# A change to a kernel

A Trainium2 kernel in raw Bass. Each change is traced through the code before it is run; then its result is given, and at the end why.

## The inputs

From the reference program:

~~~python
D_MODEL = 2048
BATCH = 1
SEQ = 256
DEPTH = 2
N_META = 16
N_A = DEPTH // 2
N_B = DEPTH - N_A
HG_KDIM = 128
HG_HEADS = D_MODEL // HG_KDIM
HG_FDIM = HG_HEADS * HG_KDIM
HG_VDIM = D_MODEL // HG_HEADS
CHUNK = 64
FOX_HEADS = 16
FOX_HDIM = D_MODEL // FOX_HEADS
Q_BLOCK = 128
EPS = 1e-6
MASK_VALUE = -1e30
DEPTH_2 = 1
D_MIX = D_MODEL
CONV_CH = D_MIX // 2
HEAD_DIM = 64
N_Q_HEADS = (D_MIX - CONV_CH) // HEAD_DIM
N_KV_HEADS = 2
GQA_GROUP = N_Q_HEADS // N_KV_HEADS
ATTN_CH = N_Q_HEADS * HEAD_DIM
KV_CH = N_KV_HEADS * HEAD_DIM
IN_COLS = 2 * CONV_CH + ATTN_CH + 2 * KV_CH
CONV_K = 31
WINDOW = 128
BLOCK = 128
ROT_DIM = HEAD_DIM // 4
ROPE_THETA = 500000.0
N_KEYS = 128
N_EXPERTS = N_KEYS * N_KEYS
PEER_HEADS = 8
PEER_KEY_DIM = 256
PEER_HALF = PEER_KEY_DIM // 2
PEER_TOPK = 16
PEER_CHUNK = 128
_drawn_inputs = setup_inputs
def setup_inputs(seed=0):
    out = dict(first_inputs(seed))
    for name, value in second_inputs(seed + 1).items():
        if name != "x":
            out[name + "_2"] = value
    return out
def setup_inputs(seed=0):
    import zlib
    import numpy as np
    out = dict(_drawn_inputs(seed))
    spreads = {}
    factors = {'gamma_lb': 3.989,
     'a_out_norm': 2.921,
     'kv_norm': 5.494,
     'fox_b_f': 3.08,
     'fox_k_norm': 7.097,
     'b_norm': 5.394,
     'b_q_norm': 7.122,
     'norm1_g_2': 9.299,
     'conv_ln_g_2': 28.96,
     'conv_ln_b_2': 30.04,
     'q_norm_g_2': 31.841,
     'k_norm_g_2': 32.836,
     'attn_sinks_2': 57.656,
     'norm2_g_2': 21.488,
     'b_in_2': 8.0,
     'conv_dw_b_2': 8.0}
    for name, (base, spread) in spreads.items():
        noise = np.random.default_rng([zlib.crc32(name.encode()), seed]).standard_normal(out[name].shape)
        drawn = base * np.exp(spread * noise) if base else spread * noise
        out[name] = __import__('jax').numpy.asarray(drawn.astype(out[name].dtype))
    for name, factor in factors.items():
        out[name] = (out[name] * factor).astype(out[name].dtype)
    return out
~~~

## The kernel

This version passes the check below. Parts that the changes do not touch are left out, as marked.

~~~python
from contextlib import ExitStack
import numpy as np
import concourse.bass as bass
from concourse import mybir
ALU = mybir.AluOpType
ACT = mybir.ActivationFunctionType
F32 = mybir.dt.float32
F32R = mybir.dt.float32r
BF16 = mybir.dt.bfloat16
U32 = mybir.dt.uint32
I32 = mybir.dt.int32
AX_X = mybir.AxisListType.X
P = 128
D = 2048
KT = D // P
META = 16
SEQ = 256
L = META + SEQ
HEADS = 16
EPS = 1e-6
NEG = -1e30
CH = 64
NCH = SEQ // CH
MID = CH // 2 - 1
# ... lines 25 to 74 left out
MASK_H = 2 * P + META
TAB_H = MASK_H + L
MASK_F = 2 * META + 3 * P
MASK_S = 3 * P
TAB_S = MASK_S + 2 * P
def constants():
# ... lines 81 to 98 left out
    reset[META::CH] = 0.0
# ... lines 100 to 108 left out
    m[:, MASK_H:TAB_H] = reset
    m[:, TAB_H + MASK_F + MASK_S:-P] = rot
    m[:, -P:] = r[:, None] // HD == r[None, :] // HD
    same = r[:, None] // CH == r[None, :] // CH
    m[:, 0:2 * P] = np.tile(same & (r[:, None] <= r[None, :]), (1, 2))
    m[:META, 2 * P:MASK_H] = r[:META, None] <= r[None, :META]
    k1, k2 = np.arange(META + P)[None, :], np.arange(L)[None, :]
    f = m[:, TAB_H:TAB_H + MASK_F]
    f[:, :META + P] = np.where(k1 <= META + r[:, None], 0.0, NEG)
    f[:, META + P:] = np.where(k2 <= META + P + r[:, None], 0.0, NEG)
# ... lines 119 to 125 left out
def static(v):
    return isinstance(v, int)
def need(eng, sem, value):
    if not static(value) or value > 0:
        eng.wait_ge(sem, value)
def within(i, n):
    return not static(i) or 0 <= i < n
class Chain:
    def __init__(self, eng, sem):
        self.eng, self.sem, self.base, self.n = eng, sem, 0, 0
# ... lines 136 to 160 left out
    def next(self):
        t = Tile.__new__(Tile)
        t.k = T_CONV if static(self.n) and self.n == T_WOUT - 1 else self.k + 1
        t.q = (self.q + 1) % 4
        t.m = self.m + (self.q == 3)
        t.n = self.n + 1
        return t
def build(nc, hT_in, params_in, consts_in, masks_in, pos_in, keys_in, w_in, u_in, v_in, out):
    with ExitStack() as ctx:
        def sem(name):
            return ctx.enter_context(nc.semaphore(name))
        def tensor(stack, name, shape, dt=F32, **kw):
            return stack.enter_context(nc.sbuf_tensor(name, shape, dt, **kw))
# ... lines 174 to 197 left out
        bank = [ctx.enter_context(nc.psum_tensor(f"bank{i}", [P, 512], F32)) for i in range(4)]
        bank_pair = [ctx.enter_context(nc.psum_tensor(f"banks{i}", [P, 2, 512], F32)) for i in (4, 6)]
        bank += [pair[:, i, :] for pair in bank_pair for i in range(2)]
        g = Named()
        with ExitStack() as st:
            (g.qr, g.fr, g.vr, g.zr, g.qs, g.fg, g.kk, g.zs, g.sq_q, g.sq_f, g.sq_z, g.logf, g.cum, g.dmid, g.dlast,
             g.e_mid, g.e_nmid, g.e_cum, g.e_last, g.qi, g.ki, g.qe, g.ks, g.osq, g.lnv, g.rn, g.on, g.mm) = (
                tensor(st, "g_" + name, [P, L]) for name in ("qr", "fr", "vr", "zr", "qs", "fg", "kk", "zs", "sq_q",
                                                             "sq_f", "sq_z", "logf", "cum", "dmid", "dlast", "e_mid",
                                                             "e_nmid", "e_cum", "e_last", "qi", "ki", "qe", "ks",
# ... lines 208 to 213 stand in the diff
            g.oml = tensor(st, "g_oml", [P, KT])
            g.tmp = tensor(st, "g_tmp", [P, 4, KT])
            g.mask = tensor(st, "g_mask", [P, TAB_H])
        f = Named()
        with ExitStack() as st:
            f.kT = tensor(st, "f_kT", [P, HEADS, L])
            f.vT = tensor(st, "f_vT", [P, HEADS, L])
            f.LF = tensor(st, "f_LF", [P, SEQ])
            f.LA = tensor(st, "f_LA", [P, SEQ], BF16)
# ... lines 223 to 227 left out
            with ExitStack() as s2:
                (f.kr, f.ksq, f.lnv, f.rn) = (
                    tensor(s2, "fk_" + name, [P, L]) for name in ("kr", "ksq", "lnv", "rn"))
                (f.fx, f.fa, f.fl, f.fF, f.ones) = (
                    tensor(s2, "ff_" + name, [HEADS, L]) for name in ("fx", "fa", "fl", "fF", "ones"))
                f.part = tensor(s2, "ff_part", [HEADS, 2, L], BF16)
            with ExitStack() as s2:
                (f.qr, f.qn, f.zr, f.zz, f.mm) = (
                    tensor(s2, "fq_" + name, [P, SEQ]) for name in ("qr", "qn", "zr", "zz", "mm"))
                f.qsq, f.zsig, f.qrn = sq2[:, 0, 0:SEQ], sq2[:, 1, 0:SEQ], root[:, 0:SEQ]
                f.vs = tensor(s2, "f_vs", [P, L])
# ... lines 239 to 245 stand in the diff
             c.half, c.cos, c.sin, c.rstd, c.ksq, c.krn) = (
                tensor(st, "c_" + name, [P, SEQ]) for name in ("gr", "ar", "sg", "kr", "vr", "v1", "k1",
                                                               "qr", "q1", "qsq", "qrn", "qn", "qf", "t1",
                                                               "half", "cos", "sin", "rstd", "ksq", "krn"))
            c.hc = tensor(st, "c_hc", [P, SEQ + TAPS - 1])
            c.acc = tensor(st, "c_acc", [P, SEQ])
            c.acc1 = tensor(st, "c_acc1", [P, SEQ])
            c.side = tensor(st, "c_side", [P, 8, SEQ])
            c.kn = tensor(st, "c_kn", [P, SEQ])
# ... lines 255 to 272 left out
        with ExitStack() as st:
# ... lines 274 to 276 left out
            with ExitStack() as s2:
                e.coef_lo = tensor(s2, "e_coef_lo", [P, 2, SEQ], F32R)
            with ExitStack() as s2:
                e.act = tensor(s2, "e_act", [P, N_ACT, SEQ])
# ... lines 281 to 304 left out
        def par(name, j=0, n=1, rows=P):
            at = PARAMS[name][0]
            return params[0:rows, bass.ds(at + j, n)]
        def con(name, rows=P):
            at, n = CONSTS[name]
            return consts[0:rows, at:at + n]
        token_at = {nc.scalar: 0, nc.vector: 0, nc.gpsimd: 0}
        def lone(eng):
            token_at[eng] = (token_at[eng] + 1) % 8
            k = 8 * list(token_at).index(eng) + token_at[eng]
            if eng is nc.scalar:
                eng.activation(token[:, k:k + 1], con("one"), ACT.Copy)
# ... lines 317 to 324 left out
        def at3(t, j, cols=slice(None)):
            return t[:, bass.ds(j, 1), cols]
# ... lines 327 to 347 left out
        preset = sem("preset")
        ones_set = sem("ones_set")
        cols_all, cols_q = slice(0, L), slice(META, L)
        block = ctx.enter_context(nc.Block())
        def split_hi(act, t):
            act.wait_ge(w_loaded[t.q], 16 * t.m + 16)
            for half in range(2):
                need(act, halves_done, 2 * t.n + half - 3 if not static(t.n) or t.n not in RESUMED else 2 * T_CONV)
                act.activation(whi[:, (2 * t.q + half) % 4, :], raw[:, t.q, half * 1024:(half + 1) * 1024],
                               ACT.Copy).then_inc(w_hi_done, 1)
        def split_lo(eng, t, half):
            eng.wait_ge(w_hi_done, 2 * t.k + half + 1)
            slot, at = (2 * t.q + half) % 4, slice(half * 1024, (half + 1) * 1024)
            eng.tensor_tensor(wlo[:, t.q, at], raw[:, t.q, at], whi[:, slot, :].bitcast(F32),
                              ALU.subtract).then_inc(w_lo_done[half], 1)
        def project(te, t, x, cols, skipped=0, ps=None, halves=(0, 1)):
            n = cols.stop - cols.start
            need(te, evacuated, t.n - 1 - skipped)
            ps = bank[t.q % 2][:, 0:n] if ps is None else ps
            for half in halves:
# ... lines 368 to 371 left out
                for k in range(8):
                    kk = half * 8 + k
                    hi, lo = whi[:, slot, k * P:(k + 1) * P], wlo[:, t.q, kk * P:(kk + 1) * P]
                    te.matmul(ps, hi, x[0][:, kk, cols], start=(kk == 0), stop=False)
                    te.matmul(ps, hi, x[1][:, kk, cols], start=False, stop=False)
                    last = te.matmul(ps, lo, x[0][:, kk, cols], start=False, stop=(kk == KT - 1))
                last.then_inc(halves_done, 1)
        RESUMED = (T_WOUT, T_WOUT + 1)
        def project_fp32(te, t, x, n, pieces=range(KT)):
# ... lines 381 to 421 left out
        def out_tensor(te, ch, spec):
            base, x, cols, _, _, _ = spec
            n = cols.stop - cols.start
            if base not in FIRST:
                te.wait_ge(x_split, SPLITS[base])
            def body(i):
                for s in range(4):
# ... lines 429 to 432 left out
                    else:
                        project(te, Tile(base, i, s), x, slice(0, n))
# ... lines 435 to 444 left out
        def out_scalar(act, ch, spec):
            base, _, cols, gain, y, _ = spec
            n = cols.stop - cols.start
            def body(i):
                for s in range(4):
                    j, t = out_steps(base, i, s)
                    if splits_next(base, j) and not split_before(base, j):
                        split_hi(act, t.next())
                    if within(j - 1, KT):
                        act.wait_ge(evacuated, t.n)
                        lone(act)
                        if base == T_BOUT:
                            act.activation(at3(y, j - 1), at3(hT, j - 1, cols), ACT.Copy, scale=par(gain, j - 1))\
                                .then_inc(xn1_done, 1)
                        else:
                            act.activation(at3(y[0], j - 1, slice(0, n)), at3(hT, j - 1, cols), ACT.Copy,
# ... lines 461 to 463 left out
                        act.activation(one3(sq2[:, (s - 1) % 2, 0:n]), at3(hT, j - 1, cols), ACT.Square)\
# ... lines 465 to 473 left out
        def out_vector(ve, ch, spec, halves):
            base, _, cols, gain, y, nroot = spec
            n = cols.stop - cols.start
            def body(i):
                for s in range(4):
                    j, t = out_steps(base, i, s)
                    if within(j - 1, KT):
                        ve.wait_ge(halves_done, 2 * t.n)
                        ve.tensor_tensor(at3(hT, j - 1, cols), one3(bank[(t.q + 3) % 4 % 2][:, 0:n]),
                                         at3(hT, j - 1, cols), ALU.add).then_inc(evacuated, 1)
# ... lines 484 to 486 left out
                    if within(j - 1, KT) and base != T_BOUT:
                        ve.wait_ge(x_hi_done, SPLITS[base] + j)
                        ve.scalar_tensor_tensor(at3(y[1], j - 1, slice(0, n)), at3(hT, j - 1, cols),
                                                par(gain, j - 1), at3(y[0], j - 1, slice(0, n)).bitcast(F32),
# ... lines 491 to 506 left out
        def out_pool(po, ch, spec, halves):
            base = spec[0]
            def body(i):
                for s in range(4):
                    if splits_next(base, 4 * i + s) and not split_before(base, 4 * i + s):
                        for half in halves:
                            split_lo(po, Tile(base, i, s).next(), half)
            ch.run(body, 0, 3, 1)
        masks_f, masks_c, masks_r = sem("masks_f"), sem("masks_c"), sem("masks_r")
        gates_done = sem("gates_done")
        fg_done = sem("fg_done")
        logf_done = sem("logf_done")
        cum_done = sem("cum_done")
        exps_done = sem("exps_done")
        factors_done = sem("factors_done")
        vT_done = sem("vT_done")
        v_done = sem("v_done")
        kT_done = sem("kT_done")
        kst_done = sem("kst_done")
# ... lines 526 to 532 stand in the diff
        osum_done = sem("osum_done")
        orn_done = sem("orn_done")
        m_done = sem("m_done")
# ... lines 536 to 546 stand in the diff
            def squares(k):
                for kk in range(4):
                    last = te.matmul(SUM[:, 0:L], con("ones"), sqi[:, 4 * k + kk, :], start=(k + kk == 0),
                                     stop=(k + kk == 6))
                return last
            def first_tile(t):
                te.wait_ge(first_sq, 1)
                squares(0)
                te.wait_ge(x_split, 8)
                project(te, t, xa, cols_all, halves=(0,))
                te.wait_ge(first_sq, 2)
                squares(1)
                te.wait_ge(x_split, SPLITS[T_HGRN])
                project(te, t, xa, cols_all, halves=(1,))
                te.wait_ge(sq_done, 2)
                squares(2)
                te.wait_ge(sq_done, 4)
                squares(3).then_inc(sum_done, 1)
            def body(h):
                t = [Tile(T_HGRN, h, s) for s in range(4)]
                p = h - 1
                if static(h) and h == 0:
# ... lines 569 to 574 stand in the diff
                    for n, cs in enumerate(tok):
                        te.transpose(B_VT[:, n * P:(n + 1) * P], g.vr[:, cs], con("ident"))
                    te.transpose(B_VT[0:META, 2 * P:3 * P], g.vr[:, 0:META], con("ident")).then_inc(vT_done, 1)
                if within(h, HEADS):
                    project(te, t[1], xa, cols_all)
                if static(h) and h == HEADS:
                    out_piece(te, T_AOUT, 0, range(0, 14))
                if within(p, HEADS):
                    te.wait_ge(factors_done, h)
                    need(te, kst_done, p)
                    te.transpose(B_KT[:, 0:P], g.ks[:, tok[0]], con("ident"))
                    te.transpose(B_KT[0:CH, P:2 * P], g.ks[:, META + P:META + P + CH], con("ident"))
                    te.transpose(B_KT[0:META, 2 * P:3 * P], g.ks[:, 0:META], con("ident")).then_inc(kT_done, 1)
# ... lines 588 to 594 stand in the diff
                    te.matmul(SUM[:, 0:L], con("ones"), g.osq[:], start=True, stop=True).then_inc(osum_done, 1)
                if within(h, HEADS):
                    project(te, t[2], xa, cols_all)
                if static(h) and h == HEADS:
                    out_piece(te, T_AOUT, 1, range(0, 6))
                if static(h) and h == HEADS + 1:
                    out_piece(te, T_AOUT, 1, range(10, 14))
                if within(p, HEADS):
                    te.wait_ge(kst_done, h)
                    te.wait_ge(v_done, h)
# ... lines 605 to 633 stand in the diff
            for k in range(4):
                act.wait_ge(hT_loaded[k], 16)
                for kk in range(4 * k, 4 * k + 4):
                    act.activation(xa[0][:, kk, :], hT[:, kk, :], ACT.Copy, scale=par("a_norm", kk))\
                        .then_inc(x_hi_done, 1)
                if k == 1:
                    split_hi(act, Tile(T_HGRN, 0, 0))
            for k in range(2, 4):
                act.activation(sqi[:, 4 * k:4 * k + 4, :], hT[:, 4 * k:4 * k + 4, :], ACT.Square)\
                    .then_inc(sq_done, 2)
            split_hi(act, Tile(T_HGRN, 0, 1))
            act.wait_ge(preset, 2)
# ... lines 646 to 649 left out
            def body(h):
                t = [Tile(T_HGRN, h, s) for s in range(4)]
                p = h - 1
                if within(h, HEADS) and not (static(h) and h == 0):
                    split_hi(act, t[0].next())
                if within(p, HEADS):
                    act.wait_ge(evacuated, 4 * p + 4)
                    act.activation(g.sq_f[:], g.fr[:], ACT.Sigmoid).then_inc(gates_done, 1)
                    act.activation(g.sq_q[:], g.qr[:], ACT.Sigmoid)
# ... lines 659 to 672 stand in the diff
                    act.activation(g.e_nmid[:], g.dmid[:], ACT.Exp, scale=-1.0)
                    act.activation(g.e_cum[:], g.cum[:], ACT.Exp)
                    act.activation(g.e_last[:], g.dlast[:], ACT.Exp, scale=-1.0).then_inc(exps_done, 1)
                if within(h, HEADS):
                    split_hi(act, t[2].next())
                if static(h) and h == HEADS:
                    split_hi(act, Tile(T_AOUT, 0, 1))
                if within(p, HEADS):
                    act.wait_ge(kT_done, h)
                    act.activation(g.kst[:, 0, :], B_KT[:, 0:P], ACT.Copy)
                    act.activation(g.kst[0:CH, 1, :], B_KT[0:CH, P:2 * P], ACT.Copy)
                    act.activation(g.kst[0:META, 2, :], B_KT[0:META, 2 * P:3 * P], ACT.Copy).then_inc(kst_done, 1)
                if within(h - 2, HEADS):
                    act.wait_ge(osum_done, h - 1)
                    ch.link(act.activation(g.lnv[:], SUM[:, 0:L], ACT.Ln, bias=con("eps"), scale=1.0 / P))
                    act.activation(g.rn[:], g.lnv[:], ACT.Exp, scale=-0.5).then_inc(orn_done, 1)
                if within(h, HEADS):
                    split_hi(act, t[3].next())
                if within(h - 2, HEADS):
                    act.wait_ge(m_done, h - 1)
                    lone(act)
                    act.activation(at3(xb[0], h - 2), one3(g.mm[:]), ACT.Copy).then_inc(mhi_done, 1)
            ch.run(body, 2, HEADS, 2)
# ... lines 696 to 702 stand in the diff
            ve.tensor_tensor(g.tmp[:, 3, :], par("gamma1", 0, KT), g.tmp[:, 0, :], ALU.subtract).then_inc(preset, 1)
            def square(k):
                ve.wait_ge(hT_loaded[k], 16)
                ve.tensor_tensor(sqi[:, 4 * k:4 * k + 4, :], hT[:, 4 * k:4 * k + 4, :], hT[:, 4 * k:4 * k + 4, :],
                                 ALU.mult).then_inc(first_sq, 1)
            square(0)
            for k in range(KT):
                if k == 8:
                    split_lo(ve, Tile(T_HGRN, 0, 0), 0)
# ... lines 712 to 727 left out
            def body(h):
# ... lines 729 to 734 left out
                if within(p, HEADS):
                    ve.wait_ge(gates_done, 2 * h - 1)
                    ch.link(ve.tensor_scalar(g.fg[:], g.sq_f[:], g.oml[:, bass.ds(p, 1)], g.lb[:, bass.ds(p, 1)],
# ... lines 738 to 740 left out
                    ve.tensor_tensor(g.qs[:], g.qr[:], g.sq_q[:], ALU.mult)
                    ve.wait_ge(logf_done, h)
                    ch.link(ve.tensor_tensor_scan(g.cum[:], g.mask[:, MASK_H:TAB_H], g.logf[:], 0.0, ALU.mult, ALU.add))
                    ve.tensor_copy(g.dmid[:, 0:META], g.cum[:, 0:META])
                    cc = chunks(g.cum)
                    ve.tensor_tensor(chunks(g.dmid), cc, cc[:, :, MID:MID + 1].broadcast_to([P, NCH, CH]),
                                     ALU.subtract)
                    ve.tensor_scalar(g.dlast[:, 0:META], g.cum[:, 0:META], g.cum[:, META - 1:META], None,
                                     ALU.subtract)
                    ve.tensor_tensor(chunks(g.dlast), cc, cc[:, :, CH - 1:CH].broadcast_to([P, NCH, CH]),
                                     ALU.subtract).then_inc(cum_done, 1)
                if within(h, HEADS):
                    evac(t[0], g.qr)
                    split_lo(ve, t[1].next(), 0)
                if within(p, HEADS):
# ... lines 756 to 766 stand in the diff
                    ve.wait_ge(att_done, h)
                    lone(ve)
                    ve.copy_predicated(g.att[:, 0:2 * P], g.mask[:, 0:2 * P].bitcast(U32), B_AT[:, 0:2 * P])
                    ve.copy_predicated(g.att[0:META, 2 * P:MASK_H], g.mask[0:META, 2 * P:MASK_H].bitcast(U32),
                                       B_AT[0:META, 2 * P:MASK_H]).then_inc(masked_done, 1)
                if within(h - 2, HEADS):
                    ve.wait_ge(orn_done, h - 1)
                    ch.link(ve.scalar_tensor_tensor(g.on[:], B_O[:, 0:L], par("a_out_norm", h - 2), g.rn[:],
                                                    ALU.mult, ALU.mult))
# ... lines 776 to 785 left out
                if within(p, HEADS):
                    ve.wait_ge(ds_done, h)
                    ch.link(ve.tensor_copy(g.state[:, 0, :], B_DS[:, 0:P]))
                    for c_ in range(1, NCH):
                        end = META + CH * c_ - 1
                        ins = ve.scalar_tensor_tensor(g.state[:, c_, :], g.state[:, c_ - 1, :],
                                                      g.e_cum[:, end:end + 1], B_DS[:, c_ * P:(c_ + 1) * P],
                                                      ALU.mult, ALU.add)
                        if c_ < NCH - 1:
                            ch.link(ins)
                    ins.then_inc(states_done, 1)
            ch.run(body, 2, HEADS, 2)
        def hgrn_pool(po, ch):
            split_lo(po, Tile(T_HGRN, 0, 0), 1)
            def body(h):
                for s in range(4):
                    split_lo(po, Tile(T_HGRN, h, s).next(), 1)
            ch.run(body, 0, HEADS, 0)
            split_lo(po, Tile(T_AOUT, 0, 1), 1)
# ... lines 805 to 829 left out
        def kv_scalar(act, ch):
            def body(i):
                for u in range(2):
                    h = 2 * i + u
                    tk, tv = Tile(T_KV, i, 2 * u), Tile(T_KV, i, 2 * u + 1)
                    if within(h, HEADS):
                        split_hi(act, tk.next())
# ... lines 837 to 840 left out
                    if within(h, HEADS):
                        lone(act)
                        act.activation(at3(xb[0], h), at3(hT, h), ACT.Copy, scale=par("b_norm", h))\
                            .then_inc(x_hi_done, 1)
                        split_hi(act, tv.next())
# ... lines 846 to 850 left out
            split_hi(act, Tile(T_QZ, 0, 0))
        def forget_scalar(act, ch):
            act.wait_ge(evacuated, T_FORGET + 1)
            ch.link(act.activation(f.fa[:], f.fx[:], ACT.Abs, bias=par("b_f", rows=HEADS)))
# ... lines 855 to 891 left out
        def forget_vector(ve, ch):
            ve.wait_ge(evacuated, T_FORGET + 1)
            ch.link(ve.tensor_scalar(f.fF[:], f.fx[:], par("b_f", rows=HEADS), 0.0, ALU.add, ALU.min))
# ... lines 895 to 906 left out
        def kv_pool(po, ch):
            po.memset(f.ones[:], 1.0).then_inc(ones_set, 1)
            def body(i):
                for s in range(4):
                    split_lo(po, Tile(T_KV, i, s).next(), 1)
            ch.run(body, 0, HEADS // 2, 0)
            split_lo(po, Tile(T_QZ, 0, 0), 1)
# ... lines 914 to 921 left out
        scores_done = sem("scores_done")
        logits_done = sem("logits_done")
        expp_done = sem("expp_done")
        probs_done = sem("probs_done")
        pt_done = sem("pt_done")
        ptc_done = sem("ptc_done")
        fo_done = sem("fo_done")
        fm_done = sem("fm_done")
        B_SC, B_PT, B_PM, B_FO = bank[3], bank[4], bank[5], bank[6]
# ... lines 931 to 936 stand in the diff
                    h = 2 * i + u
                    if within(h, HEADS):
                        project(te, Tile(T_QZ, i, 2 * u), xb, cols_q)
                    if static(h) and h == HEADS:
                        out_piece(te, T_BOUT, 0, range(0, 4))
                    if static(h) and h == HEADS + 1:
                        out_piece(te, T_BOUT, 1, range(4, 9))
                    if within(h - 2, HEADS):
                        te.wait_ge(ptc_done, h - 1)
                        need(te, fm_done, h - 2)
                        te.matmul(B_FO[:, 0:SEQ], f.pt[:, 3, :], f.pt[:, 0:2, :], start=True, stop=False)
                        te.matmul(B_FO[:, 0:SEQ], f.pm[:, 2, :], f.pm[:, 0:2, :], start=False, stop=False)
# ... lines 949 to 954 left out
                    if within(h - 1, HEADS):
# ... lines 956 to 958 left out
                        for n in range(2):
                            qs = slice(n * P, (n + 1) * P)
                            keys = slice(0, K0) if n == 0 else slice(0, L)
                            te.matmul(one3(B_SC[:, GS[n]]), f.qn[:, qs], at3(f.kT, h - 1, keys), start=True,
                                      stop=False)
                            last = te.matmul(B_SC[:, GS[n]], f.LA[:, qs], f.RA[:, keys], start=False, stop=True)
# ... lines 965 to 970 left out
                    if static(h) and h == 0:
                        te.wait_ge(fpart, 2)
                        for n in range(2):
                            last = te.transpose(B_FO[:, n * HEADS:(n + 1) * HEADS],
                                                f.fF[:, META + n * P:META + (n + 1) * P],
                                                con("ident", HEADS)[:, 0:HEADS])
                        last.then_inc(sums_turned, 1)
                    if within(h - 1, HEADS):
                        te.wait_ge(vs_done, h)
                        need(te, ptc_done, h - 1)
                        te.transpose(B_PT[:, 3 * P:4 * P], f.vs[:, META:K0], con("ident"))
                        te.transpose(B_PM[:, 3 * P:4 * P], f.vs[:, K0:L], con("ident"))
                        te.transpose(B_PM[0:META, 2 * P:3 * P], f.vs[:, 0:META], con("ident"))
# ... lines 984 to 987 left out
                        te.transpose(B_PT[:, 0:P], f.pr[:, META:K0], con("ident"))
                        te.transpose(B_PT[:, P:2 * P], f.pr[:, K0 + META:K0 + META + P], con("ident"))
                        te.transpose(B_PT[:, 2 * P:3 * P], f.pr[:, K0 + META + P:MASK_F], con("ident"))
                        te.transpose(B_PM[0:META, 0:P], f.pr[:, 0:META], con("ident"))
                        te.transpose(B_PM[0:META, P:2 * P], f.pr[:, K0:K0 + META], con("ident"))\
                            .then_inc(pt_done, 1)
            ch.run(body, 1, HEADS // 2, 1)
        def qz_scalar(act, ch):
            def body(i):
                for u in range(2):
                    h = 2 * i + u
                    if within(h, HEADS):
                        split_hi(act, Tile(T_QZ, i, 2 * u).next())
                    if static(h) and h == 0:
                        forget_scalar(act, ch)
                    if within(h - 2, HEADS):
# ... lines 1004 to 1010 stand in the diff
                        ch.link(act.activation(f.qrn, SUM[:, 0:SEQ], ACT.Ln, bias=con("eps"), scale=1.0 / P))
                        act.activation(f.qrn, f.qrn, ACT.Exp, scale=-0.5).then_inc(qrn_done, 1)
                    if within(h, HEADS):
                        split_hi(act, Tile(T_QZ, i, 2 * u + 1).next())
                        act.wait_ge(evacuated, Tile(T_QZ, i, 2 * u).n + 1)
                        act.activation(f.qsq, f.qr[:], ACT.Square).then_inc(qsq_done, 1)
                    if static(h) and h == HEADS:
                        split_hi(act, Tile(T_BOUT, 0, 1))
                    if within(h - 1, HEADS):
# ... lines 1020 to 1025 left out
                    if within(h - 2, HEADS):
                        act.wait_ge(fm_done, h - 1)
                        lone(act)
                        act.activation(at3(xa[0], h - 2, slice(0, SEQ)), one3(f.mm[:]), ACT.Copy)\
                            .then_inc(x_hi_done, 1)
            ch.run(body, 1, HEADS // 2, 1)
        def qz_vector(ve, ch):
            def body(i):
                for u in range(2):
# ... lines 1035 to 1045 left out
                    if within(h - 1, HEADS):
                        ve.wait_ge(qrn_done, h)
                        need(ve, scores_done, h - 1)
                        ve.scalar_tensor_tensor(f.qn[:], f.qr[:], f.qg[:, bass.ds(h - 1, 1)], f.qrn,
# ... lines 1050 to 1060 left out
                    if within(h - 1, HEADS):
                        ve.wait_ge(scores_done, h)
                        need(ve, pt_done, h - 1)
                        for n in range(2):
                            last = ve.scalar_tensor_tensor(f.pr[:, GS[n]], B_SC[:, GS[n]],
                                                           f.Fq[:, n, bass.ds(h - 1, 1)], f.mask[:, GS[n]],
# ... lines 1067 to 1084 left out
                    if within(h - 2, HEADS):
                        ve.wait_ge(x_hi_done, SPLITS[T_QZ] + h - 1)
                        ve.tensor_tensor(at3(xa[1], h - 2, slice(0, SEQ)), one3(f.mm[:]),
                                         at3(xa[0], h - 2, slice(0, SEQ)).bitcast(F32), ALU.subtract)\
                            .then_inc(x_split, 1)
            ch.run(body, 1, HEADS // 2, 1)
        def qz_pool(po, ch):
            def body(i):
                for u in range(2):
                    h = 2 * i + u
                    if within(h, HEADS):
                        split_lo(po, Tile(T_QZ, i, 2 * u).next(), 1)
# ... lines 1097 to 1102 stand in the diff
                        need(po, pt_done, h - 1)
                        po.tensor_copy(one3(f.vs[:]), at3(f.vT, h - 1)).then_inc(vs_done, 1)
                    if within(h, HEADS):
                        split_lo(po, Tile(T_QZ, i, 2 * u + 1).next(), 1)
                    if static(h) and h == HEADS:
                        split_lo(po, Tile(T_BOUT, 0, 1), 1)
                        break
            ch.run(body, 1, HEADS // 2, 1)
        def con_onehot(h):
            return consts[:, bass.ds(CONSTS["onehot"][0] + h, 1)]
# ... lines 1113 to 1134 left out
        def conv_steps(ve, k, first, part=(0, 1)):
# ... lines 1136 to 1167 left out
        def side_products(act, j):
            act.wait_ge(wt_set, j)
            need(act, acc1_done, j - 1)
            for k in range(SIDE_TAPS):
                last = act.activation(c.side[:, k, :], c.hc[:, k:k + SEQ], ACT.Copy, scale=c.wt[:, k:k + 1])
            last.then_inc(side_products_done, 1)
        def side_sum(po, j):
            po.wait_ge(side_products_done, j)
            for m, w in enumerate((4, 2, 1)):
                ins = po.tensor_tensor(c.side[:, 0:w, :], c.side[:, 0:w, :], c.side[:, w:2 * w, :], ALU.add)
                if w > 1:
                    ins.then_inc(side_step, 1)
                    po.wait_ge(side_step, 2 * (j - 1) + m + 1)
# ... lines 1181 to 1194 left out
        half_p = (slice(0, HD), slice(HD, P))
        BLOCKS = (slice(0, P), slice(P, MASK_S))
        X_ORDER = (("att", 0), ("att", 1), ("att", 2), ("att", 3), ("att", 4), ("att", 5), ("conv", 0), ("conv", 2),
                   ("att", 6), ("conv", 4), ("conv", 6), ("att", 7))
# ... lines 1199 to 1230 left out
        def swa_transposes(te, j):
# ... lines 1232 to 1237 left out
            for hh in range(2):
                for n in range(3):
                    at = slice(n * P, (n + 1) * P)
                    last = te.transpose(PS_TR[:, hh, at], c.pr[:, hh, at], con("ident"))
            last.then_inc(S.tr, 1)
        def swa_out(te, j):
# ... lines 1244 to 1246 left out
            else:
                te.wait_ge(x_split, x_count("att", j - 1))
# ... lines 1249 to 1253 left out
        def wout_piece(te, tile, k0):
# ... lines 1255 to 1259 left out
            te.wait_ge(x_split, x_count("att", k0 - 7) if k0 >= 8 else x_count("conv", k0))
# ... lines 1261 to 1353 left out
        def swa_scalar(act, ch):
# ... lines 1355 to 1372 left out
            act.activation(c.v[:], PS_V.rearrange("p (a b) -> p a b", a=2), ACT.Copy).then_inc(S.v_copy, 1)
            for s in range(1, NQ + 2):
# ... lines 1375 to 1383 left out
                if 0 <= j:
                    act.wait_ge(S.tr, j + 1)
                    need(act, S.o, j)
                    for hh in range(2):
                        last = act.activation(c.pt[:, hh, :], PS_TR[:, hh, :], ACT.Copy)
# ... lines 1389 to 1404 left out
                if s in CONV_SPLIT_AT:
                    for k in CONV_SPLIT_AT[s]:
                        act.wait_ge(S.cm, k // 2 + 1)
                        act.activation(xa[0][:, k:k + 2, 0:SEQ], c.cv[:, k:k + 2, :], ACT.Copy)\
                            .then_inc(x_hi_done, 2)
                if s in (5, 6):
                    split_hi(act, Tile(T_WOUT, 0, s - 5))
                if 0 <= j:
                    act.wait_ge(S.o, j + 1)
                    act.activation(xa[0][:, CONV_T + j, 0:SEQ], PS_O, ACT.Copy).then_inc(x_hi_done, 1)
                j = s - 1
                if j < NQ:
                    act.wait_ge(S.mx, j + 1)
                    need(act, S.tr, j)
                    for hh in range(2):
                        for n, cs in enumerate(BLOCKS):
                            act.activation(c.pr[:, hh, cs], PS_SC[:, hh, cs], ACT.Exp,
# ... lines 1422 to 1435 left out
        def swa_vector(ve, ch):
            def lo_att(j):
                ve.wait_ge(x_hi_done, x_count("att", j))
# ... lines 1439 to 1453 left out
            c1 = float(np.float32(6.28125))
            c2 = float(np.float32(two_pi - c1) - np.float32(two_pi - c1) % np.float32(2.0 ** -20))
            c3 = float(two_pi - c1 - c2)
# ... lines 1457 to 1460 left out
            for cc in (c1, c2, c3):
# ... lines 1462 to 1492 left out
            for s in range(1, NQ + 2):
# ... lines 1494 to 1501 left out
                if 0 <= j:
# ... lines 1503 to 1505 left out
                    for hh in range(2):
                        for n, cs in enumerate(BLOCKS):
                            last = ve.tensor_scalar(c.pr[:, hh, cs], c.pr[:, hh, cs], c.stat[:, hh, 10 + n:11 + n],
# ... lines 1509 to 1561 left out
        def swa_pool(po, ch):
            for k in range(CONV_T):
                side_sum(po, k + 1)
            for tile in range(2):
                for half in range(2):
                    split_lo(po, Tile(T_WOUT, 0, tile), half)
# ... lines 1568 to 1582 left out
        def route_tensor(te, ch):
            te.wait_ge(evacuated, T_PEERQ)
            def body(i):
                for s in range(TURN):
                    t, p = route_tile(i, s), s % HEAD
                    if static(i) and i + s == 0:
                        project(te, t, xb, slice(0, SEQ), skipped=2, ps=route_ps(t.q), halves=(0,))
                        out_sum(te, T_WOUT, SEQ)
                        project(te, t, xb, slice(0, SEQ), skipped=2, ps=route_ps(t.q), halves=(1,))
                    else:
                        project(te, t, xb, slice(0, SEQ), skipped=2, ps=route_ps(t.q))
# ... lines 1594 to 1608 left out
        def route_scalar(act, ch):
            def body(i):
                for s in range(TURN):
                    split_hi(act, route_tile(i, s).next())
# ... lines 1613 to 1617 left out
            for j in range(UP_FIRST[0]):
                split_hi(act, Tile(T_U[0], j // 4, j % 4).next())
# ... lines 1620 to 1623 left out
        def route_vector(ve, ch):
# ... lines 1625 to 1640 left out
            def gather(h, w):
# ... lines 1642 to 1652 left out
                ch.link(ve.tensor_reduce(dst[:, :, bass.ds(h * TOPK, TOPK)], oh4, AX_X, ALU.add))
                if w:
                    ch.link(ve.tensor_copy(r.vals[:, :, bass.ds(h * TOPK, TOPK)], r.val[:]))
# ... lines 1656 to 1716 left out
        def top8(ve, ch, src, val, idx, tile=None):
# ... lines 1718 to 1734 left out
        def route_pool(po, ch):
            def body(i):
                for s in range(TURN):
                    split_lo(po, route_tile(i, s).next(), 1)
# ... lines 1739 to 1746 left out
        def slots_tensor(te, ch):
            te.wait_ge(R.soft, 3)
            te.wait_ge(R.top, 16)
            for w, src in enumerate((e.e1, e.e2, e.gate)):
# ... lines 1751 to 1754 left out
        def slots_scalar(act, ch):
            act.wait_ge(slots_tr, 1)
            for w in range(2):
                act.activation(e.slots[:, w, :, :],
                               bank[3][:, w * SEQ:(w + 1) * SEQ].rearrange("p (a b) -> p a b", b=1)
                               .broadcast_to([P, SEQ, 2]), ACT.Copy)
            act.activation(e.slot_gate, bank[4][:, 0:SEQ], ACT.Copy).then_inc(slots_in, 1)
# ... lines 1762 to 1764 left out
        FLUSHED_AT = {b: n for n, b in enumerate((U_BANKS[FIRST_UP], 3, U_BANKS[(FIRST_UP + 1) % 4], 4,
# ... lines 1766 to 1837 left out
        def spread_in_of(act, g_, q):
# ... lines 1839 to 1843 left out
            act.activation(e.coef[:, first:SEG, q * STEP:(q + 1) * STEP],
                           S_BANKS[q % 2][:].rearrange("p (c e) -> p e c", c=STEP)[:, first:SEG, :], ACT.Copy)\
# ... lines 1846 to 1857 left out
        def first_hi(act, g_):
            act.wait_ge(coef_done, UP_BEFORE[g_] + 1)
            act.activation(e.coef_first[:], e.coef[:, 0, :], ACT.Copy).then_inc(coef_hi_done, 1)
# ... lines 1861 to 1864 left out
        def up_scalar(act, ch, g_):
            for j, (_, _, acts, _) in enumerate(up_plan(g_)):
# ... lines 1867 to 1870 left out
                if j < STATIC_UP and (g_ or j >= UP_FIRST[0]):
                    split_hi(act, Tile(T_U[g_], j // 4, j % 4).next())
# ... lines 1873 to 1880 left out
            def body(i):
                for s in range(4):
                    j, t = 4 * i + s, Tile(T_U[g_], i, s)
                    if within(j, N_UP[g_]):
                        split_hi(act, t.next())
# ... lines 1886 to 1895 left out
        def operands(ve, g_, q):
            b, at = q % 2, q + g_ * STEPS
            now = slice(q * STEP, (q + 1) * STEP)
# ... lines 1899 to 1936 left out
        def up_vector(ve, ch, g_):
# ... lines 1938 to 1945 left out
            for j, (gates, hids, _, rest) in enumerate(up_plan(g_)):
# ... lines 1947 to 2019 left out
        def down_scalar(act, ch, g_):
            def coef_hi(j, b):
                act.activation(one3(e.coef_hi[:, b, :]), at3(e.coef, j), ACT.Copy).then_inc(coef_hi_done, 1)
            act.wait_ge(coef_done, UP_BEFORE[g_] + N_UP[g_])
            def body(i):
                for s in range(4):
                    j, t = 4 * i + s, Tile(T_V[g_], i, s)
                    if within_all(t.next(), i):
                        split_hi(act, t.next())
# ... lines 2029 to 2060 left out
        def _(sp):
# ... lines 2062 to 2088 left out
            def w_tile(n):
                return w_in[bass.ds(n, 1)].rearrange("a p c -> p a c")
            weights(4, TILES, w_tile)
            for g_ in range(SEGS):
                weights(T_U[g_], T_V[g_],
                        lambda n: u_in[bass.ds(n - T_U[g_] + UP_BEFORE[g_], 1)].rearrange("a p c -> p a c"))
                weights(T_V[g_], T_V[g_] + SEG, lambda n: v_in[:, bass.ds(n - T_V[g_] + g_ * SEG, 1), :])
# ... lines 2096 to 2100 left out
        def _(te):
            ch = Chain(te, pool_chain)
            te.wait_ge(preset, 1)
# ... lines 2104 to 2116 left out
        def _(act):
# ... lines 2118 to 2136 left out
        def _(ve):
# ... lines 2138 to 2154 left out
        def _(po):
            ch = Chain(po, pool_chain)
            hgrn_pool(po, ch)
            out_pool(po, ch, OUT[0], (1,))
            kv_pool(po, ch)
            qz_pool(po, ch)
            out_pool(po, ch, OUT[1], (1,))
            swa_pool(po, ch)
            out_pool(po, ch, OUT[2], (1,))
            route_pool(po, ch)
            for j in range(UP_FIRST[0]):
                split_lo(po, Tile(T_U[0], j // 4, j % 4).next(), 1)
def kernel(**inputs):
# ... lines 2168 to 2170 left out
    def cols(v):
# ... lines 2172 to 2192 left out
    at = {**{x + i: ct[2 * k + i] for k, x in enumerate(CONV_AT) for i in range(2)},
          **{T_SWK - T_CONV + i: kvt2[i] for i in range(2)}, **{x: qt[j] for j, x in enumerate(Q_AT)}}
# ... lines 2195 to 2205 left out
    put("a_norm", cols(a["a_norm"][0]))
    put("gamma0", cols(a["gamma_lb"][0]))
    put("gamma1", cols(a["gamma_lb"][1]))
    put("a_out_norm", cols(a["a_out_norm"][0]))
    put("kv_norm", cols(a["kv_norm"]))
    put("k_norm", a["fox_k_norm"].T)
    put("b_norm", cols(a["b_norm"][0]))
    put("q_norm", a["b_q_norm"][0].T)
    put("norm1", cols(a["norm1_g_2"]))
    put("b_in", cols(np.concatenate([b2[:2 * C], q_b, b2[3 * C:]])))
    put("conv_w", a["conv_dw_w_2"].T.reshape(CONV_T, P, TAPS).transpose(1, 0, 2).reshape(P, -1))
    put("conv_b", cols(a["conv_dw_b_2"]))
    put("ln_g", cols(a["conv_ln_g_2"]))
    put("ln_b", cols(a["conv_ln_b_2"]))
    put("swq_g", np.tile(a["q_norm_g_2"], 2)[:, None])
    put("swk_g", np.tile(a["k_norm_g_2"], 2)[:, None])
    put("norm2", cols(a["norm2_g_2"]))
# ... lines 2223 to 2239 left out
~~~

## The check

Each version is built for the chip and then run in the instruction-level simulator with its race detector on. The run must end, and the outputs must be finite and agree with the reference within bounds. A version can fail by a data race, a semaphore race, a deadlock, NaN or inf, wrong values, a read of memory that it has not written, or a refusal by the build. The simulator fills memory that was never written with NaN and refuses most reads of bytes that still belong to an earlier tile.

## Change 1, to the kernel above

~~~diff
--- before.py
+++ after.py
@@ -208,6 +208,7 @@
                                                              "osq", "lnv", "rn", "on", "mm"))
             g.v = tensor(st, "g_v", [P, 3, P])
             g.kst = tensor(st, "g_kst", [P, 3, P])
+            g.vpair = tensor(st, "g_vpair", [P, 2, P])
             g.att = tensor(st, "g_att", [P, MASK_H])
             g.state = tensor(st, "g_state", [P, NCH, P])
             g.lb = tensor(st, "g_lb", [P, KT])
@@ -239,7 +240,7 @@
                 f.pr = tensor(s2, "f_pr", [P, MASK_F])
                 f.pt = tensor(s2, "f_pt", [P, 4, P])
                 f.v1 = tensor(s2, "f_v1", [P, P])
-                f.pm = tensor(s2, "f_pm", [META, 3, P])
+                f.pm = tensor(s2, "f_pm", [P, 3, P])
         c = Named()
         with ExitStack() as st:
             (c.gr, c.ar, c.sg, c.kr, c.vr, c.v1, c.k1, c.qr, c.q1, c.qsq, c.qrn, c.qn, c.qf, c.t1,
@@ -526,7 +527,6 @@
         att_done = sem("att_done")
         masked_done = sem("masked_done")
         ds_done = sem("ds_done")
-        lower_rows = sem("lower_rows")
         states_done = sem("states_done")
         o_done = sem("o_done")
         osq_done = sem("osq_done")
@@ -536,11 +536,6 @@
         mhi_done = x_hi_done
         B_VT, B_KT, B_AT, B_DS, B_O = bank[3], bank[4], bank[5], bank[6], bank[7]
         tok = [slice(META, META + P), slice(META + P, L)]
-        def span(c_):
-            if c_ == 0:
-                return slice(0, META), slice(0, META), 2
-            c1 = c_ - 1
-            return (slice(META + CH * c1, META + CH * (c1 + 1)), slice(CH * (c1 % 2), CH * (c1 % 2) + CH), c1 // 2)
         IN_ALL = 16 * 2
         def hgrn_tensor(te, ch):
             te.wait_ge(inputs_in, IN_ALL)
@@ -569,6 +564,13 @@
                     first_tile(t[0])
                 elif within(h, HEADS):
                     project(te, t[0], xa, cols_all)
+                if within(h - 2, HEADS):
+                    te.wait_ge(states_done, h - 1)
+                    for c_ in range(1, NCH + 1):
+                        cs = slice(META + CH * (c_ - 1), META + CH * c_)
+                        last = te.matmul(B_O[:, cs], g.state[:, c_ - 1, :], g.qe[:, cs], start=False,
+                                         stop=(c_ == NCH))
+                    last.then_inc(o_done, 1)
                 if within(p, HEADS):
                     te.wait_ge(evacuated, 4 * p + 3)
                     need(te, v_done, p)
@@ -588,7 +590,7 @@
                     need(te, masked_done, p)
                     for n, cs in enumerate(tok):
                         te.matmul(B_AT[:, n * P:(n + 1) * P], g.ki[:, cs], g.qi[:, cs], start=True, stop=True)
-                    te.matmul(B_AT[0:META, 2 * P:MASK_H], g.ki[:, 0:META], g.qi[:, 0:META], start=True, stop=True)\
+                    te.matmul(B_AT[:, 2 * P:MASK_H], g.ki[:, 0:P], g.qi[:, 0:META], start=True, stop=True)\
                         .then_inc(att_done, 1)
                 if within(h - 2, HEADS):
                     te.wait_ge(osq_done, h - 1)
@@ -605,29 +607,17 @@
                     need(te, states_done, p)
                     te.wait_ge(masked_done, h)
                     need(te, m_done, p)
-                    for c_ in (0, 1, 3, 2):
-                        cs, rows, n = span(c_)
-                        if c_ == 2:
-                            te.matmul(B_O[:, 0:META], g.v[0:META, 2, :], g.att[0:META, 2 * P:MASK_H], start=True,
-                                      stop=False).then_inc(lower_rows, 1)
-                            for m, cols in enumerate(tok):
-                                te.matmul(B_O[:, cols], g.v[:, m, :], g.att[:, m * P:(m + 1) * P], start=False,
-                                          stop=False)
-                            te.wait_ge(lower_rows, h)
-                        ds = te.matmul(B_DS[:, c_ * P:(c_ + 1) * P], g.kst[rows, n, :], g.v[rows, n, :],
-                                       start=True, stop=True)
-                    ds.then_inc(ds_done, 1)
+                    te.matmul(B_DS[:, 0:P], g.kst[:, 2, :], g.v[:, 2, :], start=True, stop=True)
+                    te.matmul(B_DS[:, P:3 * P], g.kst[:, 0, :], g.vpair[:], start=True, stop=True)
+                    te.matmul(B_DS[:, 3 * P:4 * P], g.kst[:, 1, :], g.v[:, 1, :], start=True, stop=True)\
+                        .then_inc(ds_done, 1)
+                    te.matmul(B_O[:, 0:META], g.v[:, 2, :], g.att[:, 2 * P:MASK_H], start=True, stop=False)
+                    for m, cols in enumerate(tok):
+                        te.matmul(B_O[:, cols], g.v[:, m, :], g.att[:, m * P:(m + 1) * P], start=False, stop=False)
                 if within(h, HEADS):
                     project(te, t[3], xa, cols_all)
                 if static(h) and h == HEADS:
                     out_piece(te, T_AOUT, 1, range(6, 10))
-                if within(p, HEADS):
-                    te.wait_ge(states_done, h)
-                    for c_ in range(1, NCH + 1):
-                        cs, _, _ = span(c_)
-                        last = te.matmul(B_O[:, cs], g.state[:, c_ - 1, :], g.qe[:, cs], start=False,
-                                         stop=(c_ == NCH))
-                    last.then_inc(o_done, 1)
             ch.run(body, 2, HEADS, 2)
         def hgrn_scalar(act, ch):
             act.wait_ge(inputs_in, IN_ALL)
@@ -659,14 +649,16 @@
                     act.activation(g.sq_z[:], g.zr[:], ACT.Sigmoid).then_inc(gates_done, 1)
                     act.wait_ge(fg_done, h)
                     act.activation(g.logf[:], g.fg[:], ACT.Ln).then_inc(logf_done, 1)
+                if within(h, HEADS):
+                    split_hi(act, t[1].next())
                 if within(h - 2, HEADS):
                     act.wait_ge(o_done, h - 1)
                     act.activation(g.osq[:], B_O[:, 0:L], ACT.Square).then_inc(osq_done, 1)
-                if within(h, HEADS):
-                    split_hi(act, t[1].next())
                 if within(p, HEADS):
                     act.wait_ge(vT_done, h)
                     act.activation(g.v[:, 0:2, :], B_VT[:, 0:2 * P].rearrange("p (a b) -> p a b", a=2), ACT.Copy)
+                    act.activation(g.vpair[0:CH, 0, :], B_VT[0:CH, 0:P], ACT.Copy)
+                    act.activation(g.vpair[CH:P, 1, :], B_VT[CH:P, 0:P], ACT.Copy)
                     act.activation(g.v[0:META, 2, :], B_VT[0:META, 2 * P:3 * P], ACT.Copy).then_inc(v_done, 1)
                     act.wait_ge(cum_done, h)
                     act.activation(g.e_mid[:], g.dmid[:], ACT.Exp)
@@ -696,7 +688,9 @@
         def chunks(ap):
             return ap[:, META:L].rearrange("p (c t) -> p c t", t=CH)
         def hgrn_vector(ve, ch):
-            ve.memset(g.att[:], 0.0).then_inc(preset, 1)
+            for t in (g.att, g.v, g.kst, g.vpair):
+                last = ve.memset(t[:], 0.0)
+            last.then_inc(preset, 1)
             ve.wait_ge(inputs_in, IN_ALL)
             ch.link(ve.tensor_tensor(g.tmp[:, 0, :], par("gamma0", 0, KT), par("gamma1", 0, KT), ALU.max))
             ve.tensor_tensor(g.tmp[:, 2, :], par("gamma0", 0, KT), g.tmp[:, 0, :], ALU.subtract)
@@ -756,11 +750,13 @@
                     ve.wait_ge(exps_done, h)
                     ve.tensor_tensor(g.ks[:], g.kk[:], g.e_last[:], ALU.mult)
                     ve.tensor_tensor(g.ki[:], g.kk[:], g.e_nmid[:], ALU.mult)
-                    ve.tensor_tensor(g.qi[:], g.qs[:], g.e_mid[:], ALU.mult)
-                    ve.tensor_tensor(g.qe[:], g.qs[:], g.e_cum[:], ALU.mult).then_inc(factors_done, 1)
+                    ve.tensor_tensor(g.qi[:], g.qs[:], g.e_mid[:], ALU.mult).then_inc(factors_done, 1)
                 if within(h, HEADS):
                     evac(t[1], g.fr)
                     split_lo(ve, t[2].next(), 0)
+                if within(p, HEADS):
+                    need(ve, o_done, p)
+                    ve.tensor_tensor(g.qe[:], g.qs[:], g.e_cum[:], ALU.mult)
                 if static(h) and h == HEADS:
                     split_lo(ve, Tile(T_AOUT, 0, 1), 0)
                 if within(p, HEADS):
@@ -931,6 +927,7 @@
         K0 = META + P
         GS = (slice(0, K0), slice(K0, MASK_F))
         sums_turned = sem("sums_turned")
+        pm_set = sem("pm_set")
         def qz_tensor(te, ch):
             def body(i):
                 for u in range(2):
@@ -1004,7 +1001,10 @@
                         act.wait_ge(pt_done, h - 1)
                         need(act, fo_done, h - 2)
                         act.activation(f.pt[:], B_PT[:].rearrange("p (a b) -> p a b", a=4), ACT.Copy)
-                        act.activation(f.pm[:], B_PM[0:META, 0:3 * P].rearrange("p (a b) -> p a b", a=3), ACT.Copy)
+                        if static(h) and h == 2:
+                            act.wait_ge(pm_set, 1)
+                        act.activation(f.pm[0:META, :, :],
+                                       B_PM[0:META, 0:3 * P].rearrange("p (a b) -> p a b", a=3), ACT.Copy)
                         act.activation(f.v1[:], B_PM[:, 3 * P:4 * P], ACT.Copy).then_inc(ptc_done, 1)
                     if within(h - 1, HEADS):
                         act.wait_ge(qsum_done, h)
@@ -1097,6 +1097,7 @@
                     if static(h) and h == 1:
                         po.wait_ge(fpart, 2)
                         po.wait_ge(kn_done, HEADS)
+                        po.memset(f.pm[:], 0.0).then_inc(pm_set, 1)
                     if within(h - 1, HEADS):
                         need(po, scores_done, h - 1)
                         po.tensor_tensor(f.LA[:], f.LF[:], con_onehot(h - 1).broadcast_to([P, SEQ]), ALU.mult).then_inc(aug_done, 1)
~~~

### Trace

**1. Hunks in order.**
- `g.vpair` [P,2,P] is new, 1024 bytes per partition in the `g` stack.
- `f.pm` goes from [META,3,P] to [P,3,P].
- `lower_rows` and `span` are removed.
- `hgrn_tensor`: the state matmuls into `B_O` move to the next trip, after `project(t[0])`, under `h - 2`. The meta `B_AT` product writes 128 rows. The `B_DS` products become three full-height matmuls.
- `hgrn_scalar`: the `osq` block moves behind `split_hi(t[1].next())`, and two `vpair` copies are added.
- `hgrn_vector`: four memsets sit under one `preset`. `g.qe` moves later, behind `need(ve, o_done, p)`.
- `qz`: `pm_set` is new. `f.pm` is written on rows 0:META only, and Pool memsets it at h == 1.

**2. Do the new `B_DS` products give the old chunks?** Chunk 0 was rows 0:16 of slot 2; now all 128 rows are used. `g.kst[META:,2,:]` and `g.v[META:,2,:]` stay zero, since ScalarE writes only `[0:META, 2, :]`. Chunks 1 and 2 are `g.kst[:,0,:]` against `g.vpair`, whose first half holds v rows 0:64 and whose second holds rows 64:128, with zeros elsewhere. Columns P:3P therefore receive chunks 1 and 2. Chunk 3 uses `g.kst[0:CH,1,:]` with zero rows below, against finite `g.v[:,1,:]`. The values agree. A 3-D moving operand of 256 columns into a 2-D output already appears with `f.pt[:, 0:2, :]`, and it fits one bank.

**3. Are the zeros set before use?** `last.then_inc(preset, 1)` is on the `vpair` memset. VectorE is strict FIFO, so the three earlier memsets end before it. ScalarE has `act.wait_ge(preset, 2)` before `body`, so its copies land on top of the zeros. TensorE reads behind `v_done` and `kst_done`. The rewrite of `vpair` in trip h+1 follows `vT_done`, which comes after trip h's matmuls on TensorE, whose matmuls complete in program order.

**4. Is the wide `B_AT` legal and harmless?** The stationary `g.ki[:, 0:P]` is fully written. `copy_predicated` still reads `B_AT[0:META, ...]`, and the lower rows of `g.att` keep zero, so `g.v[:, 2, :]` against `g.att[:, 2P:]` adds nothing new.

**5. The moved state matmuls.**
- Trip h=2: TensorE waits `states_done` 1, raised in VectorE's trip 1, then raises `o_done` to 1. ScalarE waits `o_done, h - 1` = 1. VectorE's `need(ve, o_done, p)` with p=1 asks for 1.
- Trip 9: `states_done` 8, `o_done` 8, and VectorE asks for p=8.
- Trip 16: VectorE asks for 15, and TensorE raises 15 for head 14. Trip 17 raises 16 for head 15, and ScalarE waits 16.

`qe` for head h-2 is rewritten only after `o_done` h-1. Its new value is covered by `states_done`, raised later on the same engine.

**6. Is there a cycle?** In trip h, `o_done` depends on `project(t[0])` and the preceding trip's states. VectorE evacuates t[0] and t[1] before its wait, and `project(t[1])` comes after `o_done` on TensorE without needing `qe`. ScalarE's `split_hi(t[1].next())` needs halves from t[0], which precede `o_done`. No cycle appears.

**7. `B_O` accumulation.** The start matmul on `B_O[:, 0:META]` clears the bank's bits, as the Trainium skill's PSUM page describes for `first_mm`; the token columns are then overwritten. The states add one trip later, and no other group opens in bank 7 between. The next start follows `need(te, m_done, p)`, after VectorE has read head h-2. The removed `lower_rows` ordered partial-row matmuls, and those no longer exist.

**8. `e_cum` and `qs`.** ScalarE rewrites `e_cum` after `cum_done` h+1, which VectorE raises after trip h's `qe` and states. `qs` is rewritten on VectorE behind `ve.wait_ge(gates_done, 2 * h - 1)`, which ScalarE raises after waiting for `evacuated` 4p + 4, an increment that VectorE makes after the preceding trip's `qe`. Both are covered.

**9. Space.** `f.pm` keeps its bytes per partition. `g` grows 1 KiB to about 40 KiB, while the printed `f` tensors already exceed that (`kT` and `vT` alone take 34816). No space concern follows.

**10. Does the `pm_set` wait exist in the program?** `ch.run(body, 1, HEADS // 2, 1)` appears to give static i=0 and i=8, judging by the hgrn loop's use of 2, HEADS, 2. Then h=2 belongs to the static trip i=1, and `static(h) and h == 2` emits the wait. The order would hold without it too: Pool's `vs_done` copy follows the memset, each core taking its own partitions in order; TensorE waits `vs_done` before `pt_done`, and ScalarE waits `pt_done` 1. The `f.pm` write is thus ordered after the memset.

**11. What did the memset's bytes hold before?** Both `with ExitStack() as s2` blocks start at the same point of the `f` stack. In the first, `kr, ksq, lnv, rn` take 4352 bytes, `fx, fa, fl, fF, ones` take 5440 (to 9792), and `f.part` [16,2,272] BF16 takes 9792 to 10880. In the second, `qr..mm` take 5120, `vs` to 6208, `pr` to 7872, `pt` to 9920, `v1` to 10432, and `pm` 10432 to 11968. `f.pm` covers the last 448 bytes of `f.part` on partitions 0 to 15.

**12. Is `f.part` finished with when Pool clears it?** Before this change the first write of `f.pm` was ScalarE's, after `pt_done` 1, hence after scores that use `f.RA`. Now the order on Pool is `wait_ge(fpart, 2)`, `wait_ge(kn_done, HEADS)`, memset, and only afterwards `need(po, scores_done, ...)`. From its name and its count of two, `fpart` 2 marks the two halves of `f.part` as written; TensorE uses the same wait before reading `f.fF`. A consumer of `f.part`, moving the halves into `f.RA`, must start after that count. `kn_done` concerns the normalised keys and says nothing about such a read. The consumer's lines are left out, so its identity is not shown. No printed wait ties Pool to its completion; the waits shown cover the forget stage's writers only.

**13. Weighing.** The hgrn rewrite closes on every count. The riskiest access is `po.memset(f.pm[:], 0.0)`: it moves the first write of these bytes from behind the scores to just behind `fpart` 2, over the tail of `f.part`. The likely first failure is an unordered write against the read of `f.part`. A pass remains possible if an unseen line orders that read.

Verdict before the run: it fails with a data race (chance of passing: 40 in 100).

### Result

The version passed the check. It also gave the right result on a Trainium2 chip.

## Why change 1 passed

A near version read memory that it had not written, or went out of bounds:

~~~text
RuntimeError: Attempt to read data for sbuf tensor f_pm (id: 90) accessed memory that's partially uninitialized
~~~

From that version to this one:

~~~diff
--- before.py
+++ after.py
@@ -928,4 +928,5 @@
         GS = (slice(0, K0), slice(K0, MASK_F))
         sums_turned = sem("sums_turned")
+        pm_set = sem("pm_set")
         def qz_tensor(te, ch):
             def body(i):
@@ -1001,5 +1002,8 @@
                         need(act, fo_done, h - 2)
                         act.activation(f.pt[:], B_PT[:].rearrange("p (a b) -> p a b", a=4), ACT.Copy)
-                        act.activation(f.pm[0:META, :, :], B_PM[0:META, 0:3 * P].rearrange("p (a b) -> p a b", a=3), ACT.Copy)
+                        if static(h) and h == 2:
+                            act.wait_ge(pm_set, 1)
+                        act.activation(f.pm[0:META, :, :],
+                                       B_PM[0:META, 0:3 * P].rearrange("p (a b) -> p a b", a=3), ACT.Copy)
                         act.activation(f.v1[:], B_PM[:, 3 * P:4 * P], ACT.Copy).then_inc(ptc_done, 1)
                     if within(h - 1, HEADS):
@@ -1094,4 +1098,5 @@
                         po.wait_ge(fpart, 2)
                         po.wait_ge(kn_done, HEADS)
+                        po.memset(f.pm[:], 0.0).then_inc(pm_set, 1)
                     if within(h - 1, HEADS):
                         need(po, scores_done, h - 1)
~~~

The near version broke at `f.pm`, now `[P, 3, P]`. `te.matmul(B_FO[:, 0:SEQ], f.pm[:, 2, :], f.pm[:, 0:2, :], start=False, stop=False)` reads all 128 partitions, but ScalarE fills only `f.pm[0:META, :, :]`. Rows 16 to 127 have one writer: `po.memset(f.pm[:], 0.0).then_inc(pm_set, 1)`.

The near version lacks that memset, and its run ends with `f_pm` "partially uninitialized". The message names the tensor, not the instruction; the reader is likely this matmul. The check's refusal of this read of unwritten memory decides the case. With the memset those rows add zero products.

Order would hold even if `act.wait_ge(pm_set, 1)` were not emitted. Pool issues the memset before the first `vs_done` copy, both from partition 0, so each core does them in turn. TensorE waits `vs_done` before raising `pt_done`, and ScalarE waits `act.wait_ge(pt_done, h - 1)` before writing `f.pm`.

In the HGRN half, the full-height products rest on the memsets of `g.att`, `g.v`, `g.kst` and `g.vpair`, and the moved state matmuls on the wait for `o_done` before `g.qe` is rewritten.

The trace in hindsight. Steps 12 and 13 went wrong. Step 12 says "A consumer of `f.part`, moving the halves into `f.RA`, must start after that count". That took the name `fpart` to mean the writes. Nothing printed shows what raises it, and a count raised by the consumer would order the memset. The overlap itself is recounted as 448 bytes (10432 to 10880), assuming both inner stacks start together. Step 13 then ranked an open question as the likely first failure; the race detector reported no such race.

No step asked who fills rows 16 to 127 for the full-height matmul on `f.pm`, the risk that the near run shows. Step 10 had the memset and the `vs_done` chain, but treated them only as write ordering.

Step 9's conclusion holds, but its parenthesis does not show it: `kT` and `vT` take 34816 bytes, less than the 40256 of `g`. With `LF`, `LA` and the 11968-byte inner block the printed `f` tensors come to 48320 and do exceed it.

To carry over. When matmul operands are widened from a few partitions to all of them, check that the added rows are written and finite in both operands and zero in at least one before the first read, and that a wait or an explicit drain orders that zeroing ahead of the partial writes.
